# A change to a kernel

A Trainium2 kernel in Tile. Each change is traced through the code before it is run; then its result is given, and at the end why.

## The inputs

From the reference program:

~~~python
D_MODEL = 2048
BATCH = 1
SEQ = 512
DEPTH = 1
DEC_BATCH = 8
DEC_SEQ = 1
PAST_LEN = 256
PAGE_SIZE = 128
M_HEADS = 4
M_DK = 128
M_DV = 256
F_HEADS = 8
F_DH = 128
D_FF = 5632
CONV_W = 3
CHUNK = 128
Q_BLOCK = 128
NORM_EPS = 1e-6
M_QK = M_HEADS * M_DK
M_V = M_HEADS * M_DV
F_W = F_HEADS * F_DH
SPLIT_SIZES = (M_QK, M_QK, M_V, M_V, M_HEADS, M_HEADS, F_W, F_W, F_W, F_HEADS, D_MODEL, D_MODEL)
SPLIT_POINTS = tuple(sum(SPLIT_SIZES[:i + 1]) for i in range(len(SPLIT_SIZES) - 1))
P_IN = sum(SPLIT_SIZES)
IDX_M_FORGET = 5
IDX_F_FORGET = 9
kernel_name = 'hybrid_mlstm_fox_convffn_adaln_step'
~~~

The reference program's inputs, by name, type and shape:

~~~text
x_prompt: float32 [1, 512, 2048]
x_sample: float32 [8, 1, 2048]
c_prompt: float32 [1, 2048]
c_sample: float32 [8, 2048]
cache_k: float32 [1, 20, 128, 8, 128]
cache_v: float32 [1, 20, 128, 8, 128]
cache_logf: float32 [1, 20, 128, 8]
page_table: int32 [8, 2]
state_C: float32 [1, 8, 4, 256, 128]
state_n: float32 [1, 8, 4, 128]
state_m: float32 [1, 8, 4]
state_conv: float32 [1, 8, 2, 5632]
w_ada: float32 [1, 2048, 12288]
b_ada: float32 [1, 12288]
norm1_w: float32 [1, 2048]
w_in: float32 [1, 2048, 10256]
b_in: float32 [1, 10256]
m_hnorm_w: float32 [1, 1024]
f_qnorm_w: float32 [1, 128]
f_knorm_w: float32 [1, 128]
w_proj_a: float32 [1, 1024, 2048]
w_proj_b: float32 [1, 1024, 2048]
w_out: float32 [1, 2048, 2048]
norm2_w: float32 [1, 2048]
w_ffn_in: float32 [1, 2048, 11264]
conv_w: float32 [1, 3, 5632]
conv_b: float32 [1, 5632]
w_ffn_out: float32 [1, 5632, 2048]
~~~

## The kernel

This version passes the check below. Parts that the changes do not touch are left out, as marked.

~~~python
from contextlib import ExitStack
import numpy as np
import concourse.bass as bass
import concourse.tile as tile
from concourse import mybir
from concourse._compat import with_exitstack
from concourse.masks import make_identity
F32 = mybir.dt.float32
F32R = mybir.dt.float32r
BF16 = mybir.dt.bfloat16
I32 = mybir.dt.int32
AF = mybir.ActivationFunctionType
# ... lines 13 to 16 left out
KC = DM // P
# ... lines 18 to 23 left out
FH = 8
DK = 128
DFF = 5632
KF = DFF // P
# ... lines 28 to 51 left out
def tile_hybrid_step(ctx: ExitStack, tc: tile.TileContext, I, O):
# ... lines 53 to 95 left out
    xs = [st("x") for _ in range(KC)]
# ... lines 97 to 120 left out
    sel = mconst([P, FH], "sel", F32R)
    V.tensor_tensor(sel, ident[:, :FH], ident[:, 32:32 + FH], op=ALU.add)
# ... lines 123 to 137 left out
    def on(f, *a):
        return lambda: f(*a)
# ... lines 140 to 250 left out
    def run_pairs(units, late, start=-2):
        loads = {1: ((0, 0),), 2: ((1, 0), (1, 1)), 5: ((0, 1),)}
        for t in range(start, 7 * len(units) + 5):
            u, r = divmod(t, 7)
            now, nxt = (units[v] if 0 <= v < len(units) else None for v in (u, u + 1))
            for d in (2, 1):
                if 0 <= u - d < len(units):
                    units[u - d].after(r + 7 * d)
# ... lines 259 to 267 left out
            for d in (2, 1):
                if 0 <= u - d < len(units):
                    units[u - d].then(r + 7 * d)
# ... lines 271 to 299 left out
    def sums_r(parts):
        ps = [mm_ps("ms") for _ in range(2)]
# ... lines 302 to 335 left out
    class First:
# ... lines 337 to 386 left out
        def steps(self, c0, n):
            return [lambda s=s: self.part(c0, n, s) for s in range(KC // 2)] + [on(self.sums, n), on(self.finish, c0, n)]
    def ada_steps(which):
# ... lines 390 to 401 left out
        return [on(part, k) for k in range(0, KC, 2)] + [lambda: ada_store(which, box[1])]
# ... lines 403 to 421 left out
    groups = [(c0, j0, min(m, NPRE - j0)) for c0, _ in phases for j0 in range(0, NPRE, m)]
    raws = []
    def load_group(*js):
        if groups:
# ... lines 426 to 433 left out
            return on(rows, js[0], m) if js else None
# ... lines 435 to 576 left out
    for i, (c0, n) in enumerate(phases):
        todo = {j: [] for j in range(NPRE)}
        def put(j, f, *a):
            todo[j].append(on(f, *a))
# ... lines 581 to 641 left out
        for j in range(NPRE):
            for _ in range(visits.get(j, 0)):
                steps.pop(0)()
            for _ in range(PRE_STEPS):
# ... lines 646 to 711 left out
    lfg = mconst([P, NS * NPG, FH], "lfg")
# ... lines 713 to 715 left out
    acc, gt, _ = w_in("gates")
# ... lines 717 to 744 left out
    lfx = mconst([FH, NS], "lfx")
# ... lines 746 to 755 left out
    def g_cumsum():
# ... lines 757 to 777 left out
        nf = st("nf")[:FH, :SEQ]
        S.mul(nf, psf[32:40, :], -1.0)
        R["nF"] = rows_r(nf, FH)
# ... lines 781 to 798 left out
        for hh in range(MH):
# ... lines 800 to 818 left out
        hh = H.i
# ... lines 820 to 826 left out
        H.masks = nmb, dg
    def m_decay(H):
        hh = H.i
        nmb, dg = H.masks
        H.masks = None
        H.we = tiny("we")
        S.activation(H.we[:, :NB], aT[:, :, hh], AF.Exp, bias=nmb[:, SEQ - 1:SEQ])
        H.dts = []
# ... lines 835 to 862 left out
        H.pr = tiny("pr")
# ... lines 864 to 866 left out
        hh = H.i
# ... lines 868 to 870 left out
        H.ssc = ssc = tiny("ssc")
        H.sden = sden = tiny("sden")
# ... lines 873 to 899 left out
        hh = H.i
        Db, Ib = scb[:, hh, 0], scb[:, hh, 1]
        dv = tiny("dv")
        H.cq = cq = tiny("cq")
# ... lines 904 to 933 left out
        H.rd = rd = st("rd")
# ... lines 935 to 956 left out
        H.kt = st("kt")
# ... lines 958 to 966 left out
        H.kt = H.vt = None
    def m_tokens(H):
# ... lines 969 to 976 left out
        sq = [pt("sq") for _ in range(2)]
# ... lines 978 to 980 left out
        H.sq = parts_r(sq[0], V)
    def m_out(H, follows):
        between = [on(m_masks, follows), on(m_decay, follows)] if follows else ()
        r = rsqrt(sums_r(H.sq), 1.0 / 256, add=H.rd, between=between)
        H.rd = None
# ... lines 986 to 998 left out
    mheads = [Head() for _ in range(MH)]
    for hh, H in enumerate(mheads):
        H.i, H.vt, H.hm, H.v, H.o = hh, [], [], [], []
        H.q = m_proj("q")
        H.k = m_proj("k")
        if hh == 0:
            bg += [on(m_masks, H), on(m_decay, H)]
        else:
            bg += [None, None]
        bg += [on(m_rows, H), None, None, None]
        for j in range(NB):
            bg += [on(m_scores, H, j), None]
        bg += [on(m_dots, H)]
        H.v = [m_proj("v"), m_proj("v")]
        bg += [None, on(m_values, H, 0), on(m_values, H, 1), on(m_states, H), None, on(m_den, H), None, on(m_bound, H),
               on(m_keys, H), None, None, None, on(m_num, H, 0), None, on(m_num, H, 1), None, on(m_state, H)]
        H.o = [m_proj("o"), m_proj("o")]
        follows = mheads[hh + 1] if hh + 1 < MH else None
        bg += [None] * 9 + [on(m_tokens, H)] + [None] * 6 + [on(m_out, H, follows)]
    H = mheads = follows = None
# ... lines 1019 to 1032 left out
    hX = {n: [None] * 8 for n in range(1, 8)}
    for i in range(8):
        (ah, al), (bh, bl) = h[i], h[8 + i]
        hX[1][i], hX[2][i], hX[3][i] = (ah[:, :HN], al[:, :HN]), (bh[:, :HN], bl[:, :HN]), (bh[:, HN:N], bl[:, HN:N])
    dxf = dp.tile([16, P, 528], F32R, tag="dxf", name="dxf")
    def h_sums(i):
        u = [pt("hu") for _ in range(2)]
# ... lines 1040 to 1046 left out
        for n, f in ((5, b11), (6, b22), (7, b12), (4, b21)):
            t = st("hf", F32R) if n in (5, 6) else pt("hf", F32R)
            hX[n][i] = hi, lo = parts_of(t)
# ... lines 1050 to 1056 left out
    class GatePair(Pair):
        def __init__(self, gates):
            self.gates = gates
            super().__init__([I["w_in"][49 + g] for g in gates], hX, ORDER)
# ... lines 1061 to 1096 left out
    dv = dram([FH, P, N], "dv")
    class ValuePair(GatePair):
        def __init__(self, heads):
            self.heads = heads
            self.chunks = [25 + 3 * hh + 2 for hh in heads]
            Pair.__init__(self, [I["w_in"][i] for i in self.chunks], hX, ORDER)
        def out(self, e):
            hh = self.heads[e]
# ... lines 1105 to 1124 left out
    dqk = dram([2, FH, P, N], "dqk")
# ... lines 1126 to 1132 left out
    class QueryPair(GatePair):
        def __init__(self, hh):
            self.hh = hh
            self.chunks = [25 + 3 * hh, 25 + 3 * hh + 1]
            self.sq, self.parts = {}, {}
            Pair.__init__(self, [I["w_in"][i] for i in self.chunks], hX, ORDER)
        def after(self, r):
            b = [col(C_BIN + i - 1) for i in self.chunks]
            if r == 7:
                self.t = [pt("fq"), pt("fk")]
                S.activation(self.t[1][:, :HN], self.x, AF.Identity, bias=b[1], scale=-1.0)
            if r == 8:
                S.activation(self.t[1][:, HN:N], self.tt[:, HN:N], AF.Identity, bias=b[1], scale=-1.0)
                S.activation(self.t[0][:, :HN], self.tt[:, :HN], AF.Identity, bias=b[0])
                S.activation(self.t[0][:, HN:N], self.tg[:, :HN], AF.Identity, bias=b[0])
                self.tt = self.tg = None
        def then(self, r):
            for what, e in {8: ((self.square, 0),), 9: ((self.cast, 0), (self.square, 1)), 10: ((self.cast, 1),),
                            11: ((self.sums, 0),), 12: ((self.sums, 1),)}.get(r, ()):
                what(e)
        def square(self, e):
            self.sq[e] = pt("sq")
            S.activation(self.sq[e][:, :N], self.t[e][:, :N], AF.Square)
            G.dma_start(dqk[e, self.hh], self.t[e][:, :N])
            self.t[e] = None
        def cast(self, e):
            sq = self.sq.pop(e)
            self.parts[e] = hi, lo = pt("hi", F32R), pt("lo", F32R)
            S.copy(hi[:, :N], sq[:, :N])
            V.tensor_tensor(lo[:, :N], sq[:, :N], hi[:, :N].bitcast(F32), op=ALU.subtract)
        def sums(self, e):
            v = pt("rv")
            for p, a, b in sums_r(self.parts.pop(e)):
                S.copy(v[:1, a:b], p[:1])
            G.dma_start(dss[e, self.hh:self.hh + 1], v[:1, :N])
    def root_load():
        root["v"] = v = pt("rv")
        nc.sync.dma_start(v[:, :65], dss.rearrange("e h n -> (e h n)").rearrange("(p c) -> p c", p=P))
    def root_make():
        v, r, u = root.pop("v")[:, :65], pt("rr")[:, :65], pt("rt")[:, :65]
        V.tensor_scalar(v, v, 1.0 / DK, EPS, op0=ALU.mult, op1=ALU.add)
        log_exp()
        S.activation(r, v, AF.Ln)
        S.activation(r, r, AF.Exp, scale=-0.5)
        S.activation(u, r, AF.Square, scale=0.5 ** 0.5)
        V.tensor_tensor(u, u, v, op=ALU.mult)
        V.scalar_tensor_tensor(r, u, 1.5, r, op0=ALU.subtract, op1=ALU.mult)
        G.dma_start(drr.rearrange("e h n -> (e h n)").rearrange("(p c) -> p c", p=P), r)
    def rows_load():
        root["x"], root["r"] = pt("xr"), pt("rb")
        for e in range(2):
            o = slice(e * 64, e * 64 + 64)
            nc.sync.dma_start(root["x"][:, o].rearrange("p (h n) -> p h n", h=FH),
                              dqk[e, :, :, SEQ:N].rearrange("h p n -> p h n"))
            nc.sync.dma_start(root["r"][:, o].rearrange("p (h n) -> p h n", h=FH),
                              drr[e, :, SEQ:N].partition_broadcast(P))
    def rows_make():
        x, r = root.pop("x"), root.pop("r")
        V.tensor_tensor(x[:, :128], x[:, :128], r[:, :128], op=ALU.mult)
        for t, e, w in ((qS, 0, qwc), (kS, 1, nkw)):
            for g in range(2):
                o = e * 64 + g * 32
                V.tensor_scalar(t[:, g].rearrange("p b h -> p h b"),
                                x[:, o:o + 32].rearrange("p (h b) -> p h b", h=4), w, None, op0=ALU.mult)
    dqf = dram([2, NS, 4 * P], "dqf")
    def s_rows(e):
        ps = mm_ps("qSt")
        T.transpose(ps[:32, :P], qS[:, e].rearrange("p b h -> p (b h)"), ident)
        qrow = pt("qrow")
        V.tensor_copy(qrow[:32, :P], ps[:32, :P])
        nc.sync.dma_start(dqf[e].rearrange("b (h d) -> (b h) d", h=4), qrow[:32, :P])
    def s_load(i):
        e, b = divmod(i, NS)
        qb = pt("qb")
        nc.sync.dma_start(qb[:, :512], dqf[e, b].partition_broadcast(P))
        kps = [pt("kp") for _ in range(NPG)]
        W.k[i] = qb, kps
        for g, kp in enumerate(kps):
            gather(kp[:, :512], I["cache_k"], idx_h[e][:, b * NPG + g:b * NPG + g + 1])
    MV = Ordered(tc, nc.vector)
    class Pages:
        pass
    W = Pages()
    W.v, W.k = {}, {}
    root = {}
    dss, drr = dram([2, FH, N], "dss"), dram([2, FH, N], "drr")
    def f_load(H):
        H.q, H.k, H.rq, H.rk, H.v = (st("fi") for _ in range(5))
        for t, src in ((H.q, dqk[0, H.i]), (H.rq, drr[0, H.i].partition_broadcast(P)), (H.k, dqk[1, H.i]),
                       (H.rk, drr[1, H.i].partition_broadcast(P)), (H.v, dv[H.i])):
            nc.sync.dma_start(t[:, :N], src)
    def f_norm(H):
        for t, w, r in ((H.q, qwc, H.rq), (H.k, nkw, H.rk)):
            MV.scalar_tensor_tensor(t[:, :N], t[:, :N], w, r[:, :N], op0=ALU.mult, op1=ALU.mult)
        G.dma_start(O["kT"][:, H.i, :], H.k[:, :N])
        H.rq = H.rk = None
    heads = []
    for hh in range(FH):
        H = Head()
        H.i, H.p, H.pt, H.fs, H.sm, H.tp = hh, [], {}, {}, {}, {}
        heads.append(H)
    H = None
    gates = list(range(NG, KC + NB2))
    others = [GatePair(gates[2 * i:2 * i + 2]) for i in range(len(gates) // 2)]
# ... lines 1237 to 1243 stand in the diff
        late_ada[k] = [wraw(I["w_ada"][k * P:(k + 1) * P, SH2 * DM + e * 1024:SH2 * DM + (e + 1) * 1024])
                       for e in range(2)]
    def late_product(k):
        if k == 0:
            late_ada["ps"] = mm_ps("adp")
        raw = late_ada.pop(k)
        ada_mm(late_ada["ps"], [(k, raw[g // 2][:, g % 2 * 512:(g % 2 + 1) * 512], k == 0, k == KC - 1)
                                for g in range(4)], False)
        if k == KC - 1:
# ... lines 1253 to 1262 stand in the diff
    for j in range(KC):
        if j == KC - 3:
            early = {c: wraw(I["w_pa"][c]) for c in range(j, KC)}
        if j == KC - 2:
            units[0].load((1, 0), (1, 1))
        if j == KC - 1:
            units[0].load((0, 0), (0, 1))
        acc = dense(I["w_pa"][j], ya, "pa", raw=early.pop(j, None))
        if j == KC - 1:
            with tc.high_priority():
                units[0].ahead(-2)
                units[0].ahead(-1)
        if j < NG:
            t = sgs[j]
            V.tensor_tensor(z2(t), acc, z2(t), op=ALU.mult)
        else:
            t = pt("pao")
            S.copy(z2(t), acc)
        G.dma_start(dmg[j], t[:, :N])
        if j % 2 == 0 and j < KC - 2:
            h_sums(j // 2)
        if j == KC - 3:
            h_sums(KC // 2 - 1)
    assert not pending
    ya = sgs = t = None
    T, V, S = (Ordered(tc, e) for e in (T, V, S))
    for n in (7, 4):
        for i in range(8):
            t = st("hf", F32R)
            G.dma_start(t[:, :N], dxf[i + 8 * (n == 4)][:, :N])
            hX[n][i] = parts_of(t)
    run_pairs(units, late_steps, 0)
    hX = units = t = None
    T, V, S = nc.tensor, nc.vector, nc.scalar
    ups = st("ups")
    G.memset(ups[:, :P], 1.0)
    G.affine_select(ups[:, :P], ups[:, :P], pattern=[[-1, P]], compare_op=ALU.is_gt, fill=0.0,
                    base=0, channel_multiplier=1)
    lfd = mconst([FH, NS, FH], "lfd")
    V.tensor_tensor(lfd, lfx.unsqueeze(2).to_broadcast([FH, NS, FH]),
                    ident[:FH, :FH].unsqueeze(1).to_broadcast([FH, NS, FH]), op=ALU.mult)
    lg4 = lfg.rearrange("p (b g) h -> p g b h", g=NPG)
    psb = mm_ps("sbias")
    o0 = psb[:, 0:64].rearrange("p (b h) -> p b h", b=NS)
    o1 = psb[:, 64:128].rearrange("p (b h) -> p b h", b=NS)
    T.matmul(o0, ups[:, :P], lg4[:, 0], start=True, stop=False)
    T.matmul(o0, ones, lg4[:, 1], start=False, stop=False)
    T.matmul(o0, ones[:FH, :], lfd, start=False, stop=True)
    T.matmul(o1, ups[:, :P], lg4[:, 1], start=True, stop=False)
    T.matmul(o1, ones[:FH, :], lfd, start=False, stop=True)
    sbias = mconst([P, NPG, NS, FH], "sbias", tag="m0")
    V.tensor_copy(sbias, psb[:, :128].rearrange("p (g b h) -> p g b h", g=NPG, b=NS))
    vS = mconst([P, FH, NS], "vS")
    nc.sync.dma_start(vS, dv[:, :, SEQ:N].rearrange("h p n -> p h n"))
    yf = []
    log_exp()
    def highs(src, name, n):
        hi, lo = st(name + "h", F32R), st(name + "l", F32R)
        S.copy(hi[:, :n], src[:, :n])
        return hi, lo
    def lows(parts, src, n):
        hi, lo = parts
        MV.tensor_tensor(lo[:, :n], src[:, :n], hi[:, :n].bitcast(F32), op=ALU.subtract)
    def f_split(H):
        H.qr, H.kr = highs(H.q, "fq", SEQ), highs(H.k, "fk", SEQ)
    def f_split_low(H):
        lows(H.qr, H.q, SEQ)
        lows(H.kr, H.k, SEQ)
    def f_values(H):
        H.ps = ps = mm_ps("vtp")
        for j in range(NB):
            T.transpose(ps[:, j * P:(j + 1) * P], H.v[:, j * P:(j + 1) * P], ident)
        H.vt = highs(ps, "fv", 3 * P)
        H.last = st("last")
        S.copy(H.last[:, :P], ps[:, 3 * P:])
        H.v = None
    def f_values_low(H):
        lows(H.vt, H.ps, 3 * P)
        H.ps = None
    def f_forget(H):
        psb = spread(R["nF"], H.i, "nFb")
        H.nf = st("nfb")
# ... lines 1345 to 1353 left out
        H.fs[i] = ps
# ... lines 1355 to 1363 left out
        H.sm[i] = sm
# ... lines 1365 to 1377 left out
        H.pt[j] = highs(ps, "fp", w)
        H.tp[j] = ps
# ... lines 1380 to 1394 left out
        H.vt = H.last = H.y = None
    sc = mconst([P, NPG, NS, FH], "sc", tag="m1")
    pp = st("pp")
    yS = mconst([P, NS, FH], "yS")
    def s_scores(i):
        e, b = divmod(i, NS)
        qb, kps = W.k.pop(i)
        for g, kp in enumerate(kps):
            MV.tensor_tensor(kp[:, :512], kp[:, :512], qb[:, :512], op=ALU.mult)
            MV.tensor_reduce(sc[:, g, b, e * 4:e * 4 + 4], kp[:, :512].rearrange("p (h d) -> p h d", h=4),
                            axis=AX.X, op=ALU.add)
    def s_bias():
        MV.tensor_tensor(sc, sc, sbias, op=ALU.add)
    def s_turn():
        pqk = pt("pqk")[:, :64]
        MV.tensor_tensor(pqk.rearrange("p (b e h) -> p e b h", b=NS, e=2), qS, kS, op=ALU.mult)
        W.ps = ps = mm_ps("sS")
        for g in range(NPG):
            T.transpose(ps[:64, g * P:(g + 1) * P], sc[:, g].rearrange("p b h -> p (b h)"), ident)
        T.matmul(ps[:64, 256:257], pqk, ones[:, 0:1], start=True, stop=True)
    def s_max():
        ps = W.ps
        W.sm = sm = tiny("smx")
        MV.tensor_reduce(sm[:64, 0:1], ps[:64, :257], axis=AX.X, op=ALU.max)
        MV.tensor_scalar(sm[:64, 0:1], sm[:64, 0:1], -1.0, None, op0=ALU.mult)
        S.activation(pp[:64, :257], ps[:64, :257], AF.Exp, bias=sm[:64, 0:1], accum_out=sm[:64, 1:2])
        W.ps = None
    def s_scale():
        sm = W.sm
        MV.reciprocal(sm[:64, 1:2], sm[:64, 1:2])
        MV.tensor_scalar(pp[:64, :257], pp[:64, :257], sm[:64, 1:2], None, op0=ALU.mult)
        W.sm = None
    def s_weights():
        W.ps = ps = mm_ps("sPT")
        for g in range(NPG):
            T.transpose(ps[:, g * 64:(g + 1) * 64], pp[:64, g * P:(g + 1) * P], ident[:64, :64])
        T.matmul(ps[:, 128:192], pp[:64, 256:257].to_broadcast([64, P]), ident[:64, :64], start=True, stop=True)
        G.memset(pp[:, :512], 0.0)
    def s_places():
        ps = W.ps
        MV.tensor_tensor(yS, ps[:, 128:192].rearrange("p (b h) -> p b h", b=NS),
                         vS.rearrange("p h b -> p b h"), op=ALU.mult)
        pz = pp[:, :512].rearrange("p (g b i) -> p g b i", g=NPG, b=NS)
        MV.tensor_copy(pz[:, :, :, :FH], ps[:, :128].rearrange("p (g b h) -> p g b h", g=NPG, b=NS))
        W.pz = pz
        W.ps = None
    def s_gather(i):
        e, g, b = i // 8 % 2, i // 4 % 2, i // 16 * 4 + i % 4
        W.v[i] = (pt if i // 4 % 2 else st)("vp")
        gather(W.v[i][:, :512], I["cache_v"], idx_h[e][:, b * NPG + g:b * NPG + g + 1])
    def s_attend(n):
        g = n % 2
        if g == 0:
            W.o = mm_ps("sO")
        for b4 in range(4):
            T.matmul(W.o[32 * b4:32 * b4 + 32, :], W.pz[:, g, n // 4 * 4 + b4, :], W.v.pop(n * 4 + b4)[:, :512],
                     start=(g == 0), stop=(g == NPG - 1), tile_position=(0, 32 * b4))
        if g == 1:
            W.ob = pt("ob")
            S.copy(W.ob[:, :512], W.o)
    def s_heads(i):
        W.ps = ps = mm_ps("sOT")
        for h4 in range(4):
            T.transpose(ps[:, h4 * P:(h4 + 1) * P], W.ob[:, h4 * P:(h4 + 1) * P], ident)
    def s_add(i):
        bg4, e = divmod(i, 2)
        ps = W.ps
        W.ps = None
        for h4 in range(4):
            hh = e * 4 + h4
            MV.tensor_tensor(yS[:, bg4 * 4:bg4 * 4 + 4, hh], yS[:, bg4 * 4:bg4 * 4 + 4, hh],
                            ps[:, h4 * P:(h4 + 1) * P].rearrange("p (b i) -> p b i", b=4)[:, :, hh], op=ALU.add)
    plan = {}
    def put(s, f, *a):
        plan.setdefault(s, []).append(on(f, *a))
    def y_split(hh):
        yf[hh] = highs(yf[hh], "yf", SEQ), yf[hh]
    def y_low(hh):
        yf[hh], src = yf[hh]
        lows(yf[hh], src, SEQ)
    def y_sample(hh):
        hi, lo = yf[hh]
        S.copy(hi[:, SEQ:N], yS[:, :, hh])
        MV.tensor_tensor(lo[:, SEQ:N], yS[:, :, hh], hi[:, SEQ:N].bitcast(F32), op=ALU.subtract)
    HP = 22
# ... lines 1480 to 1486 stand in the diff
        put(b + 5, f_values_low, H)
        put(b + 1, f_forget, H)
        put(b + 3, f_values, H)
        for s, i in ((8, 0), (9, 1), (11, 2), (12, 3)):
            put(b + s, f_scores, H, i)
            put(b + s + 1, f_max, H, i)
            put(b + s + 3, f_scale, H, i)
        for j in range(3):
            put(b + 19 + j, f_turn, H, j)
            put(b + 21 + j, f_turn_low, H, j)
        for j in range(NB):
            put(b + 26 + j, f_attend, H, j)
        put(max(148 + 4 * hh, b + 31), y_split, hh)
        put(max(148 + 4 * hh, b + 31) + 1, y_low, hh)
    for i in range(16):
        if i > 1:
            put(6 + 7 * i, s_load, i)
        put(18 + 7 * i, s_scores, i)
    put(126, s_bias)
    put(127, s_turn)
    put(129, s_max)
    put(131, s_scale)
    put(132, s_weights)
    put(134, s_places)
    for i in range(8):
        put(126 + i, s_gather, i)
    for n in range(8):
        t = 137 + 5 * n
        put(t, s_attend, n)
        for i in range(n * 4 + 8, min(n * 4 + 12, 32)):
            put(t + 1 + i % 4, s_gather, i)
        if n % 2:
            put(t + 7, s_heads, n // 2)
            put(t + 8, s_add, n // 2)
    for hh in range(FH):
        put(183 if hh < FH - 1 else 188, y_sample, hh)
    def run(fs):
        for f in fs:
            f()
    assert not bg
    bg += [on(run, plan[i]) if i in plan else None for i in range(max(plan) + 1)]
    H = None
    mg = [None] * KC
    def fetch_gate(j):
        mg[j] = st("sgm")
        nc.sync.dma_start(mg[j][:, :N], dsg[j])
    for j in range(NB2, KC):
        i = 1 + 24 + 24 + KC + j
        acc = dense(I["w_in"][i], h, "gate")
        t = st("sgm")
        S.activation(z2(t), acc, AF.Identity, bias=col(C_BIN + i - 1))
        G.dma_start(dsg[j], t[:, :N])
    t = None
    flush()
    order = [j for i in range(8) for j in (i, 8 + i)]
    for j in order[:4]:
        fetch_gate(j)
    h = None
    mX = {n: [None] * 8 for n in range(1, 8)}
    def hl_parts(pool, tag, src, n=N):
        hi, lo = (pool.tile([P, 528], F32R, tag=tag, name=nm("mf")) for _ in range(2))
        S.copy(hi[:, :n], src[:, :n])
        V.tensor_tensor(lo[:, :n], src[:, :n], hi[:, :n].bitcast(F32), op=ALU.subtract)
        return [(hi[:, o:o + HN], lo[:, o:o + HN]) for o in (0, HN)]
    def m_first(i):
        a = mg[i]
        hi, lo = mX[1][i] = parts_of(st("mf", F32R))
        S.copy(hi, a[:, :HN])
        V.tensor_tensor(lo, a[:, :HN], hi.bitcast(F32), op=ALU.subtract)
    def m_second(i):
        mX[2][i], mX[3][i] = hl_parts(hp, "hl", mg[8 + i])
    def quarters(i):
        return [t[:, o:o + HN] for t in (mg[i], mg[8 + i]) for o in (0, HN)]
    def m_sums(i, part):
        b11, b12, b21, b22 = quarters(i)
        if part == 0:
            V.tensor_tensor(b11, b11, b12, op=ALU.subtract)
            V.tensor_tensor(b12, b22, b12, op=ALU.subtract)
        if part == 1:
            V.scalar_tensor_tensor(b22, b22, -1.0, b11, op0=ALU.mult, op1=ALU.subtract)
# ... lines 1567 to 1675 left out
    units = [WoPair(c) for c in range(0, KC, 2)]
    early = {}
    for n, j in enumerate(order):
        if n == KC - 3:
            early = {c: wraw(I["w_pb"][c]) for c in order[n:]}
        if n == KC - 2:
# ... lines 1682 to 1691 left out
            units[0].load((0, 0), (0, 1))
        if n == KC - 1:
            units[0].load((1, 0), (1, 1))
# ... lines 1695 to 1701 left out
        if n == KC - 1:
            with tc.high_priority():
                units[0].split(1)
                units[0].total(1)
                units[0].total(2)
                units[0].total(4)
                units[0].split(3)
# ... lines 1709 to 1744 left out
    W2 = units[-1]
# ... lines 1746 to 1754 left out
    def half_squares(z):
        a, b = z * HN, (z + 1) * HN
        if z:
            W2.sq = [pt("sq") for _ in range(2)]
# ... lines 1759 to 1772 left out
    run_pairs(units, {
# ... lines 1774 to 1776 left out
    mX = units = None
# ... lines 1778 to 1972 left out
    class Whole:
# ... lines 1974 to 1979 left out
        def split_features(self, i):
            t = self.raw.pop(("f", i))
            hi, lo = (hp.tile([P, 528], F32R, tag="hl", name=nm("fe")) if i < 2 else st("fe", F32R) for _ in range(2))
# ... lines 1983 to 1991 left out
        def products(self, c):
            out = self.acc[c] = [mm_ps("fo")[:, :HN] for _ in range(2)]
# ... lines 1994 to 2003 left out
        def turn(self, c):
# ... lines 2005 to 2008 left out
            for _ in range(2 if c % 3 == 1 else 1):
# ... lines 2010 to 2012 left out
        def begin(self, t):
# ... lines 2014 to 2030 left out
            return {t - 5: a, t - 3: b(0), t - 2: b(2), t - 1: b(4), **{t + c: on(self.turn, c) for c in range(5)}}
    def forms_of(f0):
        fX = {n: [None] * 8 for n in range(1, 8)}
        raw, b4 = {}, []
        def load(i):
            if i < 8:
                raw[i] = [pt("fr") for _ in range(2)]
# ... lines 2038 to 2082 left out
        steps = [on(load, 0)]
        for i in range(8):
            steps += [on(one, i), on(two, i)]
        return fX, steps + [on(one, 8)], [on(last, j) for j in range(4)]
# ... lines 2087 to 2111 left out
    def rest_of(whole, units, last):
        for c in range(5, KC - 2):
            whole.turn(c)
            if c == KC - 4:
                units[0].load((0, 0), (1, 0), (1, 1))
        units[0].load((0, 1))
        late = {-2: on(whole.turn, KC - 2), -1: on(whole.turn, KC - 1)}
        late.update({r: on(lambda r: (r == 0 and whole.out(KC - 1), last[r]()), r) for r in range(4)})
        return late
    box = {}
    def g2_load(k):
        ts = box[k] = [(pt if k % 2 else st)("ar") for _ in range(4)]
# ... lines 2124 to 2142 left out
    for k in range(0, KC, 2):
        t = 7 * (4 + 2 * k)
        g2.update({t + 1: on(g2_load, k), t + 2: on(g2_load, k + 1), t + 5: on(g2_product, k)})
    g2.update({7 * 36: g2_out, 7 * 36 + 2: g2_turn})
    units = [FfnPair(f) for f in range(3, KF)]
    units[0].load((0, 0), (1, 0), (1, 1), (0, 1))
    whole = [Whole(0), Whole(KF // 2)]
    pairs1, pairs2 = units_of(whole[0], NR), units_of(whole[1], KF // 2 + NR)
    run_pairs(units, {-2: lambda: eight(2, 1, 1, (0, 1), w), -1: lambda: (whole_copy(2), sum_parts(7)),
                         1: lambda: sum_parts(4), 2: lambda: whole_conv(2), 3: lambda: whole_gate(2),
                         **g2, **whole[0].begin(7 * len(units))})
    G.dma_start(O["cvp"], cvp)
    G.dma_start(O["cvs"], stc)
    X = xa = hb = acc = units = w = None
    units, last = pairs1
    run_pairs(units, {**rest_of(whole[0], units, last), **whole[1].begin(7 * len(units))})
    units, last = pairs2
    run_pairs(units, rest_of(whole[1], units, last))
    cf.release()
_OUTS = {
    "yT": [P, KC, N], "kT": [P, FH, N], "vT": [P, FH, N], "lf": [FH, N],
# ... lines 2164 to 2166 left out
def _pack(inp):
# ... lines 2168 to 2188 left out
    for h in range(FH):
# ... lines 2190 to 2206 left out
    d["cache_logf"] = a["cache_logf"].reshape(-1, FH)
# ... lines 2208 to 2243 left out
~~~

## The check

Each version is built for the chip and then run in the instruction-level simulator with its race detector on. The run must end, and the outputs must be finite and agree with the reference within bounds. A version can fail by a data race, a semaphore race, a deadlock, NaN or inf, wrong values, a read of memory that it has not written, or a refusal by the build. The simulator fills memory that was never written with NaN and refuses most reads of bytes that still belong to an earlier tile. Tile gives a tile its slot at its first write; tiles of one tag take their slots in the order in which the code first writes them, while other ready work may be reordered; a deadlock over slots is found when the kernel is built.

## Change 1, to the kernel above

~~~diff
--- before.py
+++ after.py
@@ -1237,7 +1237,7 @@
     others[1:1] = [ValuePair((2 * i, 2 * i + 1)) for i in range(FH // 2)]
     units = []
     for hh in range(FH):
-        units += [QueryPair(hh)] + [others.pop(0) for _ in range(1 + hh % 2)]
+        units += [QueryPair(hh), others.pop(0)]
     units += others
     late_ada = {}
     def late_load(k):
@@ -1253,10 +1253,10 @@
             late_ada["sb"] = ada_out(late_ada.pop("ps"), 4)
     def late_turn():
         ada_store(SH2, late_ada.pop("sb"))
-    t0 = 7 * (len(units) - 2)
-    late_steps = {7 * (KC + 2): late_turn, t0 + 1: root_load, t0 + 3: root_make, t0 + 6: rows_load, t0 + 8: rows_make,
-                  t0 + 9: lambda: (hX.pop(5), f_load(heads[0])), t0 + 10: lambda: (s_rows(0), s_rows(1)),
-                  t0 + 12: lambda: (s_load(0), s_load(1)), t0 + 13: on(f_norm, heads[0])}
+    t0, tq = 7 * (len(units) - 2), 7 * (2 * FH)
+    late_steps = {7 * (KC + 2): late_turn, tq + 2: root_load, tq + 5: root_make, tq + 8: rows_load, tq + 11: rows_make,
+                  tq + 14: lambda: (s_rows(0), s_rows(1)), t0 + 9: lambda: (hX.pop(5), f_load(heads[0])),
+                  t0 + 11: lambda: (s_load(0), s_load(1)), t0 + 13: on(f_norm, heads[0])}
     for k in range(KC):
         late_steps.update({7 * (1 + k) + 3: on(late_load, k), 7 * (1 + k) + 6: on(late_product, k)})
     early = {}
@@ -1480,7 +1480,7 @@
     for hh, H in enumerate(heads):
         b = 1 + hh * HP
         if hh:
-            put(b - 18, f_load, H)
+            put(b - 20, f_load, H)
             put(b, f_norm, H)
         put(b + 2, f_split, H)
         put(b + 4, f_split_low, H)
~~~

### Trace

1. The hunks, in order.
   - Units: each head now adds one query pair and one pair from `others`, where odd heads took two. This alters the order of `Pair` work and the steps of the writes to `dqk` and `dss`.
   - `late_steps`: adds `tq = 7 * (2 * FH)`. The root, row and `s_rows` steps move to `tq` keys. `f_load` and `s_load` stay near the end on `t0` keys, with `s_load` one step earlier. Touched: `dss`, `drr`, `dqk`, `dqf`, `qS`, `kS`, the pt tiles and one `mm_ps` bank per `s_rows` call.
   - Plan: `f_load` for heads 1 to 7 moves from `b - 18` to `b - 20`, on the "fi" tiles.

2. Unit positions. Query pair hh now stands at index 2*hh: 0, 2, and so on, with head 3 at 6 and head 7 at 14. The loop pops 8 from `others`. The old loop popped 12, so the list is long enough, and `units += others` keeps the remainder. No pair is lost.

3. Is `root_load` traced after the last write of `dss`? For head 7 the unit begins at 7*14 = 98. `then` with 12 runs `self.sums(1)` at step 98 + 12 = 110. `tq` is 7*16 = 112, so `root_load` runs at 114. The writer `G.dma_start(dss[e, self.hh:self.hh + 1], v[:1, :N])` therefore precedes the reader in program order, and Tile orders the pair. For head 0, `sums` runs at steps 11 and 12; for head 3, at 53 and 54. All rows of `dss` have a writer first.

4. The chain after it: `root_make` at 117 writes `drr`; `rows_load` at 120 reads `drr` and `dqk`, whose last write comes from `square(1)` at 98 + 9 = 107. `rows_make` at 123 writes `qS` and `kS`, and `s_rows` at 126 reads `qS` and writes `dqf`. `s_load` on `t0 + 11` reads `dqf`. Passing code needed `t0 + 1` past old step 7*17 + 12 = 131, so `t0` is at least 133 and `s_load` is at 144 or later. Each read has its writer earlier.

5. Do any keys of the dict literal coincide? KC is 16: `h[i], h[8 + i]` for i below 8 covers the feature chunks, and D_MODEL / 128 gives 16. The first key, `7*(KC + 2)`, is 7*18 = 126 and carries `late_turn`. The key `tq + 14` is 112 + 14 = 126 and carries the `s_rows` lambda. They are equal. A Python dict literal keeps the last value for a repeated key, so step 126 holds only `s_rows(0), s_rows(1)`, and `late_turn` is no longer in `late_steps`.

6. Other coincidences: the late loads have keys 7*(1+k)+3, from 10 to 115, and the products 7*(1+k)+6, from 13 to 118. The `tq` keys 114, 117, 120 and 123 leave residues 2, 5, 1 and 4, so none collide. The `t0` keys have residues 2, 4 and 6 and are at least 142. Only 126 is doubled.

7. Is `late_turn` called elsewhere? The printed code names it only at its definition and in that dict. Its body is `ada_store(SH2, late_ada.pop("sb"))`. `late_product(15)` at 118 still sets `late_ada["sb"]`, and nothing printed then pops it. The bank is still evacuated by `ada_out`, so no hang follows from that.

8. What depends on it? `ada_steps` ends in `ada_store(which, box[1])` for other parts, so `ada_store` is what puts a modulation part in place. SH2 names the second shift, loaded here from `w_ada` columns `SH2 * DM` on. Its body and the reader before the FFN are left out. With the only printed store for SH2 gone, that reader meets bytes no instruction wrote.

9. The `f_load` shift: for hh = 1, b = 23 and the load is at 3; for hh = 4, b = 89 and it is at 69; for hh = 7, b = 155 and it is at 135. The preceding head's `f_norm` is at b - 22, and its `f_split` at b - 20 was appended to the plan first. `f_split_low` at b - 18 now follows the load; its q and k are live across it. Pool sizes are left out, so slot room cannot be counted.

10. Weighing: the lost `late_turn` is certain on every schedule; slot shortage is only possible and unseen. The forecast is a read of the SH2 modulation that was never written, which could also show as NaN downstream.

Verdict before the run: it reads memory that it has not written, or goes out of bounds (chance of passing: 4 in 100).

### Result

The version read memory that it had not written, or went out of bounds.

~~~text
RuntimeError: Attempt to read data for sbuf tensor ada_135 (id: 35) accessed memory that's uninitialized
~~~

## Trying a fix

Step 5 found it: `7 * (KC + 2)` and `tq + 14` are both 126, so `late_turn` vanished. The unwritten `ada_135` is likely the tile that its `ada_store` should fill. Both steps need distinct keys; `late_turn` keeps its passing place and `s_rows` moves to free key 129.

~~~diff
--- before.py
+++ after.py
@@ -1256,5 +1256,5 @@
     t0, tq = 7 * (len(units) - 2), 7 * (2 * FH)
     late_steps = {7 * (KC + 2): late_turn, tq + 2: root_load, tq + 5: root_make, tq + 8: rows_load, tq + 11: rows_make,
-                  tq + 14: lambda: (s_rows(0), s_rows(1)), t0 + 9: lambda: (hX.pop(5), f_load(heads[0])),
+                  tq + 17: lambda: (s_rows(0), s_rows(1)), t0 + 9: lambda: (hX.pop(5), f_load(heads[0])),
                   t0 + 11: lambda: (s_load(0), s_load(1)), t0 + 13: on(f_norm, heads[0])}
     for k in range(KC):
~~~

At 126 `late_turn` stores the sum evacuated at 118. `s_rows` at 129 follows `rows_make` at 123 and precedes `s_load`, at 144 or later. Key 129 has residue 3, as `t0 + 10` had, and no late load reaches it. The failing version got past the build, so its earlier `f_load` fitted its slots. The remaining risk is PSUM or slot room with `late_turn` restored, or a later fault that the unwritten read hid. Chance of passing: 88 in 100.

The patched version passed the check.

The run confirms that distinct keys cure the fault; the patched version was not run on a chip. Nothing in the change is given up: `s_rows` runs three steps later than the change had set it, still ahead of `s_load`. That the unwritten tile is the one `ada_store` fills rests on left-out lines, as the try says with "likely". The regrouped units and the `b - 20` loads passed only together.

## Why change 1 failed

The rule comes from Python: a dict literal keeps only the last value of a repeated key, so the earlier step is lost while the kernel is traced. Before the change, the row steps sat on `t0` keys, of which `t0 + 1` was already past 131, so none could meet the key of `late_turn`.

A chip would be harmed as well (not run): the store is absent from the program, so the reader would take whatever SBUF held as the shift.

The trace in hindsight. The forecast was right. Step 5 decided it by computing both keys as 126; step 8 followed that to unwritten SH2 bytes, resting on left-out lines for `ada_store` and the reader. Step 7's "The bank is still evacuated by `ada_out`" also rests on an unprinted body.

One slip, in step 9: "The preceding head's `f_norm` is at b - 22" does not hold for hh = 1. Under `if hh:` head 0 has no planned `f_norm`; it runs at `t0 + 13` in `late_steps`.

Step 9's slot doubt over `b - 20` is settled for the check: the patched version leaves that line and the new unit order alone, and it passes.

To carry over. When a change re-bases keys of scheduled steps in a dict literal or in an `update` of that dict, evaluate every key to a number and look for duplicates, since a repeated key silently drops the earlier step and any write it made.
